# A change to a kernel

A Trainium2 kernel in raw Bass. Each change is traced through the code before it is run; then its result is given, and at the end why.

## The inputs

From the reference program:

~~~python
D_MODEL = 1024
BATCH = 1
SEQ = 2048
DEPTH = 1
DEC_BATCH = 1
DEC_SEQ = 64
PAST_LEN = 256
CHUNK = 64
N_META = 16
HEAD_DIM = 64
SWA_HEADS = 8
SWA_KV_HEADS = 2
SWA_GROUP = SWA_HEADS // SWA_KV_HEADS
WINDOW = 128
WINDOW_CHUNKS = WINDOW // CHUNK
DIFF_HEADS = 4
DIFF_V_DIM = 2 * HEAD_DIM
SWA_Q_W = SWA_HEADS * HEAD_DIM
SWA_KV_W = SWA_KV_HEADS * HEAD_DIM
DIFF_QK_W = DIFF_HEADS * 2 * HEAD_DIM
DIFF_V_W = DIFF_HEADS * DIFF_V_DIM
PROJ_W = SWA_Q_W + 2 * SWA_KV_W + 2 * DIFF_QK_W + DIFF_V_W
MIX_W = SWA_Q_W + DIFF_V_W
D_FF = -(-8 * D_MODEL // (3 * 256)) * 256
ROPE_THETA = 10000.0
NORM_EPS = 1e-6
Q_BLOCK = 128
ATTN_SCALE = HEAD_DIM ** -0.5
kernel_name = 'hymba_swa_sink_diff_attn_stream_step'
_drawn_inputs = setup_inputs
def setup_inputs(seed: int = 0) -> dict:
    key = jax.random.key(seed)
    ks = jax.random.split(key, 24)
    nrm = jax.random.normal
    f32 = jnp.float32
    swa_rows = min(WINDOW, PAST_LEN)
    return {
        'x_prompt': nrm(ks[0], (BATCH, SEQ, D_MODEL), f32),
        'x_sample': nrm(ks[1], (DEC_BATCH, DEC_SEQ, D_MODEL), f32),
        'cache_swa_k': nrm(ks[2], (DEPTH, DEC_BATCH, N_META + swa_rows, SWA_KV_HEADS, HEAD_DIM), f32),
        'cache_swa_v': nrm(ks[3], (DEPTH, DEC_BATCH, N_META + swa_rows, SWA_KV_HEADS, HEAD_DIM), f32),
        'cache_diff_k': nrm(ks[4], (DEPTH, DEC_BATCH, N_META + PAST_LEN, DIFF_HEADS, 2, HEAD_DIM), f32),
        'cache_diff_v': nrm(ks[5], (DEPTH, DEC_BATCH, N_META + PAST_LEN, DIFF_HEADS, DIFF_V_DIM), f32),
        'meta_tokens': nrm(ks[6], (N_META, D_MODEL), f32),
        'norm_mix_g': 1.0 + 0.02 * nrm(ks[7], (DEPTH, D_MODEL), f32),
        'w_in': nrm(ks[8], (DEPTH, D_MODEL, PROJ_W), f32) * D_MODEL ** -0.5,
        'attn_sinks': 0.5 * nrm(ks[9], (DEPTH, SWA_HEADS), f32),
        'lambda_q1': 0.1 * nrm(ks[10], (DEPTH, HEAD_DIM), f32),
        'lambda_k1': 0.1 * nrm(ks[11], (DEPTH, HEAD_DIM), f32),
        'lambda_q2': 0.1 * nrm(ks[12], (DEPTH, HEAD_DIM), f32),
        'lambda_k2': 0.1 * nrm(ks[13], (DEPTH, HEAD_DIM), f32),
        'subln_g': 1.0 + 0.02 * nrm(ks[14], (DEPTH, DIFF_V_DIM), f32),
        'w_out': nrm(ks[15], (DEPTH, MIX_W, D_MODEL), f32) * MIX_W ** -0.5,
        'norm_ffn_g': 1.0 + 0.02 * nrm(ks[16], (DEPTH, D_MODEL), f32),
        'w_gate': nrm(ks[17], (DEPTH, D_MODEL, D_FF), f32) * D_MODEL ** -0.5,
        'w_up': nrm(ks[18], (DEPTH, D_MODEL, D_FF), f32) * D_MODEL ** -0.5,
        'w_down': nrm(ks[19], (DEPTH, D_FF, D_MODEL), f32) * D_FF ** -0.5,
        'final_norm_g': 1.0 + 0.02 * nrm(ks[20], (D_MODEL,), f32),
    }
def setup_inputs(seed=0):
    import zlib
    import numpy as np
    out = dict(_drawn_inputs(seed))
    spreads = {}
    factors = {'attn_sinks': 26.12,
     'lambda_q1': 8.0,
     'subln_g': 5.259,
     'norm_ffn_g': 4.312,
     'final_norm_g': 8.667}
    for name, (base, spread) in spreads.items():
        noise = np.random.default_rng([zlib.crc32(name.encode()), seed]).standard_normal(out[name].shape)
        drawn = base * np.exp(spread * noise) if base else spread * noise
        out[name] = __import__('jax').numpy.asarray(drawn.astype(out[name].dtype))
    for name, factor in factors.items():
        out[name] = (out[name] * factor).astype(out[name].dtype)
    return out
~~~

## The kernel

This version passes the check below. Parts that the changes do not touch are left out, as marked.

~~~python
import math
from contextlib import ExitStack
import numpy as np
import concourse.bass as bass
from concourse import mybir
f32 = mybir.dt.float32
f16 = mybir.dt.float16
bf16 = mybir.dt.bfloat16
i32 = mybir.dt.int32
ACT = mybir.ActivationFunctionType
ALU = mybir.AluOpType
AX = mybir.AxisListType
RMAX = bass.bass_isa.ReduceOp.max
P = 128
D = 1024
KC = D // P
SEQ = 2048
# ... lines 18 to 21 left out
HS = 8
KVS = 2
GRP = HS // KVS
HDIF = 4
HC = 2 * HDIF
# ... lines 27 to 32 left out
NT = SEQ // P
TS = NT
NTT = NT + 1
C_QA, C_KA, C_VA, C_QD, C_KD, C_VD = 0, 512, 640, 768, 1280, 1792
NQ = HS + HC
# ... lines 38 to 40 left out
NKT = NT + 4
# ... lines 42 to 158 left out
def phase_project(g, WH, WL, K1, VH, VL, MW):
    nc, dram = g.nc, g.dram
    with ExitStack() as ctx:
# ... lines 162 to 167 left out
        KN = g.sb("k_split", [P, HC, P], f16, ctx)
# ... lines 169 to 172 left out
        QO = g.sb("qT_hi_hi", [P, HS, P], f16, ctx)
        QT = [g.ps(f"qT_ps{n}", [P, HS * P], f16, ctx) for n in range(2)]
# ... lines 175 to 177 left out
        KT = g.ps("kT_ps", [P, HC * P], f16, ctx)
# ... lines 179 to 196 left out
        with nc.Block() as block:
            @block.sync
            def _(sp):
# ... lines 200 to 209 left out
                def store(i, last):
# ... lines 211 to 219 left out
                    m = slice(DEC, DEC + META)
# ... lines 221 to 231 left out
                def store_q1(i):
                    row, *n = (reg(x) for x in (i * P, 2 * i + 3, 2 * i + 4))
                    for part in range(2):
                        sp.wait_ge(qt_out, n[part])
                        sp.sem_inc(sp_turns, 1)
                        sp.dma_start(g.q1[bass.ds(row, P), HS * P * part:HS * P * (part + 1)],
# ... lines 238 to 240 left out
                def load_cached():
                    sp.wait_ge(lo_ok, NTT)
                    sp.wait_ge(scanned, 3 * NT)
                    for n, (at, rows) in enumerate(((0, P), (P, P), (2 * P, META))):
                        for name, a, b in (("cache_diff_k", 0, HC * HD), ("cache_diff_v", HC * HD, D)):
# ... lines 246 to 278 left out
                sp.wait_ge(stored, STORES * NT + 16 * (9 + n))
# ... lines 280 to 304 left out
            def _(dve):
# ... lines 306 to 336 left out
                def q_lo(i, part, first):
# ... lines 338 to 340 left out
                    h = slice(HS * part, HS * part + HS)
                    c = (C_QA, C_QD)[part]
                    nc.vector.scalar_tensor_tensor(QL[:, h, :], Z[:, c:c + HS * HD].rearrange("p (h d) -> p h d", d=HD), col(S_A),
# ... lines 344 to 378 left out
                for n in range(3):
                    dve.wait_ge(cache_in[n], 32)
                    dve.wait_ge(kt_ok, NTT + n)
                    split_lo(NTT + n, cached[n][:, 0:HC * HD], cached[n][:, HC * HD:D])
            @block.scalar
            def _(act):
# ... lines 385 to 409 left out
                def q_hi(i, part, first):
# ... lines 411 to 415 left out
                    nc.scalar.activation(QH[:, HS * part:HS * part + HS, :].rearrange("p h (r d) -> p h r d", r=2),
                                         Z[:, c:c + HS * HD].rearrange("p (h d) -> p h d", d=HD).unsqueeze(2)
                                         .broadcast_to([P, HS, 2, HD]), ACT.Copy, scale=col(S_A)).then_inc(qh_ok, 1)
                def qT_out(i, part):
                    act.wait_ge(qt_ok, 2 * i + part + 1)
                    act.wait_ge(q1_stored, 16 * (2 * i + part) + 16)
                    nc.scalar.activation(QO[:, :, :], QT[part][:, :].rearrange("p (h n) -> p h n", h=HS),
                                         ACT.Copy).then_inc(qt_out, 1)
                def kT_out(i):
                    act.wait_ge(kt_ok, i + 1)
                    nc.scalar.activation(K1[:, :, bass.ds(i * P, P)], KT[:, :].rearrange("p (h n) -> p h n", h=HC),
# ... lines 427 to 456 left out
                kT_out(NT)
                for part in range(2):
                    qT_out(NT, part)
                for n in range(3):
# ... lines 461 to 463 left out
                    split_hi(NTT + n, cached[n][:, 0:HC * HD], cached[n][:, HC * HD:D])
                    kT_out(NTT + n)
            @block.tensor
            def _(pe):
# ... lines 468 to 477 left out
                def k_transposes(i):
                    pe.wait_ge(kv_lo, i + 1)
                    pe.wait_ge(kt_out, i + 1)
                    for h in range(HC):
                        last = nc.tensor.transpose(KT[:, h * P:(h + 1) * P], KN[:, h, :], g.ident[:, :])
                    last.then_inc(kt_ok, 1)
                def q_transposes(i):
                    for part in range(2):
                        pe.wait_ge(qh_ok, 2 * i + part + 1)
                        pe.wait_ge(qt_out, 2 * i + part + 1)
                        for h in range(HS):
                            last = nc.tensor.transpose(QT[part][:, h * P:(h + 1) * P], QH[:, HS * part + h, :], g.ident[:, :])
                        last.then_inc(qt_ok, 1)
                def product(i, b, k, first):
# ... lines 492 to 498 left out
                    c = slice(384 * k, 384 * (k + 1))
# ... lines 500 to 519 left out
                k_transposes(NT)
                q_transposes(NT)
                for n in range(1, 4):
                    k_transposes(NT + n)
# ... lines 524 to 526 left out
    before = {0: {0: 1, 1: 1, 2: 2}, 1: {0: 2, 1: 3, 2: 3}}[b][w]
    return ((i - b) // 2) * 3 + before
def row_tiles(eng, body):
    body(0, 0, True, False)
    with eng.Fori(1, NT - 1, 2) as i:
        body(i, 1, False, False)
        body(i + 1, 0, False, False)
    body(NT - 1, 1, False, False)
    body(NT, 0, False, True)
def phase_window(g):
    nc, dram = g.nc, g.dram
    with ExitStack() as ctx:
        NW = NT + 4
        W_S, W_CW, W_CM = NT + 1, NT + 2, NT + 3
# ... lines 541 to 546 left out
        QL = g.sb("wq_lo_max", [P, HS, HD + 2], f16, ctx)
        Q1 = [g.sb(f"wqT_hi_hi{n}", [P, HS, P], f16, ctx) for n in range(2)]
        Q2 = [g.sb(f"wqT_lo_max{n}", [HD + 2, HS, P], f16, ctx) for n in range(2)]
# ... lines 550 to 552 left out
        SINK = g.sb("sinks", [P, HS], f32, ctx)
        MX = g.sb("wrow_max", [P, HS], f32, ctx)
        MU = g.sb("wrow_max_used", [P, 3, HS], f32, ctx)
        SX = [g.sb(f"wsink_exps{n}", [P, 2, HS], f32, ctx) for n in range(2)]
        DN = g.sb("wden", [P, 4, GRP], f32, ctx)
        AO = [g.sb(f"wout{n}", [P, HS * HD], f32, ctx) for n in range(2)]
        TQ = g.ps("wqT_ps", [P, HS * P], f16, ctx)
        MP = [g.ps(f"wmax_ps{n}", [P, 512], f32, ctx) for n in range(2)]
        SP = [g.ps(f"ws_ps{n}", [P, 512], f32, ctx) for n in range(3)]
# ... lines 562 to 565 left out
        q_in = [s("q_in0"), s("q_in1")]
# ... lines 567 to 583 left out
        with nc.Block() as block:
            @block.sync
            def _(sp):
                sp.dma_start(KR[:, 1:NT + 2, :], g.scr[:, :].rearrange("(t p) c -> p t c", p=P)).then_inc(kv_in, 16)
                sp.dma_start(SINK[:, :], dram["attn_sinks"].broadcast_to([P, HS])).then_inc(kv_in, 16)
# ... lines 589 to 593 left out
                def load(i, b):
# ... lines 595 to 599 left out
                    sp.dma_start(Q1[b][:, :, :].rearrange("p h n -> p (h n)"), g.q1[bass.ds(row, P), 0:HS * P]).then_inc(q_in[b], 16)
# ... lines 601 to 603 left out
                    sp.dma_start(QL[:, :, 0:HD], g.ql[bass.ds(row, P), 0:HS * HD].rearrange("p (h d) -> p h d", d=HD))\
                        .then_inc(q_in[b], 16)
                load(0, 0)
                def store(i, b):
                    row = i * P if isinstance(i, int) else sp.snap(i * P)
                    sp.wait_ge(o_out, 2 * i + 2)
                    sp.dma_start(g.mix[bass.ds(row, P), 0:HS * HD], AO[b][:, :]).then_inc(stored[b], 16)
# ... lines 611 to 616 left out
                store(NT, 0)
                sp.wait_ge(stored[0], 16 * (NT // 2 + 1))
                sp.wait_ge(stored[1], 16 * (NT // 2))
# ... lines 620 to 631 left out
            def _(dve):
# ... lines 633 to 670 left out
                def p_lo(i, u):
                    v = slice(0, HD) if u % 3 == 1 else slice(0, P)
                    dve.wait_ge(e_ok, 6 * i + u + 1)
                    nc.vector.tensor_tensor(PL[u][:, :, v], PF[u][:, :, v], PH[u][:, :, v], ALU.subtract).then_inc(pl_ok, 1)
                def normalise(i, b, j, first):
# ... lines 676 to 680 left out
                    h = slice(GRP * j, GRP * j + GRP)
# ... lines 682 to 724 left out
                normalise(NT, 0, 1, False)
            @block.scalar
            def _(act):
# ... lines 728 to 738 left out
                def q2T_out(i, b):
                    act.wait_ge(t2_ok, i + 1)
                    nc.scalar.activation(Q2[b][:, :, :], TQ[0:HD + 2, :].rearrange("p (h n) -> p h n", h=HS), ACT.Copy).then_inc(q2_out, 1)
# ... lines 742 to 744 left out
                def exps(i, u, first):
# ... lines 746 to 749 left out
                    parts = {0: ((slice(HD, HD + META), slice(0, P)),),
                             1: ((slice(HD, P), slice(0, HD)),),
                             2: ((slice(0, HD), slice(0, P)), (slice(HD, P), slice(HD, P)))}[u % 3]
# ... lines 753 to 773 left out
            def _(pe):
# ... lines 775 to 783 left out
                def q2T(i):
# ... lines 785 to 787 left out
                    for h in range(HS):
                        last = nc.tensor.transpose(TQ[0:HD + 2, h * P:(h + 1) * P], QL[:, h, :], g.ident[:, :])
                    last.then_inc(t2_ok, 1)
                def row_max(i, b, rounds=range(4)):
                    own, before, meta = key_tiles(i)
                    if 0 in rounds:
                        pe.wait_ge(q_in[b], 32 * x_count(i, b))
                    for r in rounds:
                        if not (isinstance(i, int) and i == 0 and r == 0):
                            pe.wait_ge(red_ok, 4 * i + r - 1)
                        for n in range(2):
                            h, o = 2 * r + n, 208 * n
                            k = SK[:, h // GRP, :]
                            for a, w, c in ((0, HD, before * P + HD), (HD, META, meta * P + HD), (HD + META, P, own * P)):
                                last = nc.tensor.matmul(MP[r % 2][:, o + a:o + a + w], Q1[b][:, h, :], k[:, bass.ds(c, w)],
                                                        start=True, stop=True)
                        last.then_inc(mx_ok, 1)
                def scores(i, b, u, first):
                    j = u // 3
                    if not first:
                        pe.wait_ge(e_ok, 6 * i + u - 2)
                    if u == 0:
                        pe.wait_ge(q2_out, i + 1)
                    t = unit_tile(i, u)
                    h = slice(GRP * j, GRP * j + GRP)
                    nc.tensor.matmul(SP[u % 3][:, :], SK[:, j, bass.ds(t * P, P)], Q1[b][:, h, :], start=True, stop=False)
                    nc.tensor.matmul(SP[u % 3][:, :], SK2[:, j, bass.ds(t * P, P)], Q2[b][:, h, :],
                                     start=False, stop=True).then_inc(s_ok, 1)
                def values(i, u, first):
                    j = u // 3
                    pe.wait_ge(pl_ok, 6 * i + u + 1)
                    if u % 3 == 0 and not first:
                        pe.wait_ge(o_out, 2 * i + j - 1)
                    t = unit_tile(i, u)
                    for h in range(GRP):
                        out = OP[j][:, h * SVW:(h + 1) * SVW]
                        lead = u % 3 == 0 and h == 0
                        nc.tensor.matmul(out, PH[u][:, h, :], vt(SVH, t, j), start=lead, stop=False, skip_group_check=True)
                        nc.tensor.matmul(out, PH[u][:, h, :], vt(SVL, t, j), start=False, stop=False, skip_group_check=True)
                        last = nc.tensor.matmul(out, PL[u][:, h, :], vt(SVH, t, j), start=False, stop=u % 3 == 2,
                                                skip_group_check=True)
                    last.then_inc(av_ok, 1)
                pe.wait_ge(k2_ok, 1)
                row_max(0, 0)
                q2T(0)
                scores(0, 0, 0, True)
                scores(0, 0, 1, True)
                def step(i, b, first, last):
                    for u in range(6):
                        if u < 4:
                            scores(i, b, u + 2, first and u + 2 < 3)
                        if not last:
                            if u == 1:
                                row_max(i + 1, 1 - b, (0, 1))
                            if u == 2:
                                row_max(i + 1, 1 - b, (2, 3))
                            if u == 4:
                                q2T(i + 1)
                            if u == 5:
                                scores(i + 1, 1 - b, 0, False)
                        values(i, u, first)
                    if not last:
                        scores(i + 1, 1 - b, 1, False)
                row_tiles(pe, step)
LAG = 3
RING = 5
# ... lines 854 to 859 stand in the diff
            k, g, c, kind, blocks, rows, parts, cols, buf)
class Group:
    def __init__(self, index, stage, n, h):
        self.index, self.stage, self.n, self.h = index, stage, n, h
        self.frame = n < NT // 4
        self.tile0, self.nq = (4 * n, 4) if self.frame else (TS, 1)
        self.slots = n + 2 if self.frame else 1
class Piece:
    def __init__(self, g, c, runs, outs, cost):
        self.g, self.c, self.runs, self.outs, self.cost = g, c, runs, outs, cost
def unit_shapes(gr):
    every = slice(0, P)
    t0 = gr.tile0
    if gr.frame:
        yield "meta", [(TS, 0, 0, 4)], slice(DEC, DEC + META), ((slice(DEC, DEC + META), slice(0, P)),), 4 * P
        for t in range(t0):
            yield "full", [(t, 0, 0, 4)], every, ((every, slice(0, P)),), 4 * P
        yield "diag", [(t0 + j, j * P, j, 1) for j in range(4)], every, ((every, slice(CH, P)), (slice(0, CH), slice(0, CH))), 4 * P
        yield "full", [(t0, 0, 1, 3), (t0 + 2, 3 * P, 3, 1)], every, ((every, slice(0, P)),), 4 * P
        yield "full", [(t0 + 1, 0, 2, 2)], every, ((every, slice(0, P)),), 2 * P
    else:
        yield "full", [(NT + 1, 0, 0, 1)], every, ((every, slice(0, P)),), P
        yield "full", [(NT + 2, 0, 0, 1)], every, ((every, slice(0, P)),), P
        yield "cached", [(NT + 3, 0, 0, 1)], slice(0, META), ((slice(0, META), slice(0, P)),), P
        yield "new", [(TS, 0, 0, 1)], slice(0, DEC), ((slice(0, DEC), slice(0, P)),), P
def max_pieces(gr):
    t0, n = gr.tile0 * P, gr.n
    for c in range(2):
        if not gr.frame:
            yield Piece(gr, c, [(0, 0, (NT + 1) * P, PAST + META), (0, PAST + META, TS * P, DEC)],
                        [(slice(0, P), [0, PAST + META + DEC], 0, 1, 0)], 0.5)
            continue
        for m in range(n):
            for q in range(4):
                yield Piece(gr, c, [(q, 0, 512 * m, 512)], [(slice(0, P), [0, 512], q, 1, m)], 0.7)
        for a, b in ((0, 3), (1, 2)):
            wa, wb = a * P + CH, b * P + CH
            yield Piece(gr, c, [(a, 0, t0, wa), (b, wa, t0, wb)],
                        [(slice(0, P), [0, wa], a, 1, n), (slice(0, P), [wa, wa + wb], b, 1, n)], 0.9)
        w = META + CH
        runs = []
        for q in range(4):
            runs += [(q, w * q, TS * P + DEC, META), (q, w * q + META, t0 + q * P + CH, CH)]
# ... lines 903 to 909 stand in the diff
        ring = special = 0
        self.prev, self.by_pool, self.lo_count, lo = [], [], [], [0, 0]
        for gr in self.groups:
            self.first.append(len(self.units))
            for c in range(2):
                fulls = 0
                for kind, blocks, rows, parts, cols in unit_shapes(gr):
                    k = len(self.units)
                    if kind == "full":
                        buf = ("full", ring % RING)
                        ring += 1
                    else:
                        buf = (kind, (2 * gr.index + c) % 2)
                    self.units.append(Unit(k, gr, c, kind, blocks, rows, parts, cols, buf))
                    self.prev.append(users.get(buf))
                    users[buf] = k
                    wide = gr.frame and kind == "full" and len(blocks) == 1 and cols == 4 * P
                    pool = wide and fulls % 4 in POOL_FULL
                    fulls += wide
                    self.by_pool.append(pool)
                    lo[pool] += 1
                    self.lo_count.append(lo[pool])
                self.last[gr.index, c] = len(self.units) - 1
        self.K = len(self.units)
        self.first.append(self.K)
        self.stage_first = [self.first[4 * s] for s in range(len(order))] + [self.K]
        self.pieces = [list(max_pieces(gr)) for gr in self.groups]
        self.place_pieces()
    def place_pieces(self):
        w = [0.35 if u.cols == P else 1.4 for u in self.units]
        T = [0.0]
        for x in w:
            T.append(T[-1] + x)
        todo = [p for g in self.pieces[1:] for p in g]
        cum, total = [], 0.0
        for g in self.pieces[1:]:
            total += sum(p.cost for p in g)
            cum.append(total)
        self.at = [[] for _ in range(self.K)]
        done, i = 0.0, 0
        target = 0.0
        for k in range(self.K):
            slope = 0.0
            for g in range(1, len(self.groups)):
                end = self.first[g] - 6
                if end >= k and self.release(self.groups[g].stage) <= end:
                    slope = max(slope, (cum[g - 1] - done) / (T[end + 1] - T[k]))
            target = max(target, done) + slope * w[k]
            while i < len(todo):
                p = todo[i]
                must = self.first[p.g.index] - 6 <= k
                if not must and (done + p.cost / 2 > target or self.release(p.g.stage) > k):
                    break
                self.at[k].append(p)
                done += p.cost
                i += 1
# ... lines 966 to 971 left out
            held[seq % 2] = ("piece", piece_no)
            piece_no, seq = piece_no + 1, seq + 1
        self.q2_bank, self.q2_before = {}, {}
        def transposes(g):
            nonlocal seq
            self.q2_bank[g], self.q2_before[g] = seq % 2, held[seq % 2]
            held[seq % 2] = ("q2", g)
            seq += 1
        transposes(0)
        for k in range(self.K):
            for p in self.at[k]:
                p.no, p.bank, p.before = piece_no, seq % 2, held[seq % 2]
                held[seq % 2] = ("piece", piece_no)
                piece_no, seq = piece_no + 1, seq + 1
            if k + 4 in self.first[1:-1]:
                transposes(self.first.index(k + 4))
        for g in self.pieces:
            g[-1].group_end = max(p.no for p in g)
    def release(self, stage):
        return 0 if stage < 2 else self.stage_first[stage - 1] + 4
    def starts(self, k):
        return self.first.index(k) if k in self.first[1:-1] else None
def phase_differential(g, K1, VH, VL):
    nc, dram = g.nc, g.dram
    plan = DiffPlan()
    units, groups, K = plan.units, plan.groups, plan.K
    with ExitStack() as ctx:
        K2 = g.sb("kT_hi_max", [HD + 2, HC, NKT * P], f16, ctx)
        CM = g.sb("max_row_const", [2, P], f16, ctx)
        QL = [g.sb(f"dq_lo_max{n}", [P, 4, HC, HD + 2], f16, ctx) for n in range(2)]
        Q1 = [g.sb(f"dqT_hi_hi{n}", [P, HC, 4 * P], f16, ctx) for n in range(2)]
        Q2 = [g.sb(f"dqT_lo_max{n}", [HD + 2, 2, 4 * P], f16, ctx) for n in range(2)]
        sizes = {("full", n): 4 * P for n in range(RING)}
        sizes |= {(kind, n): 4 * P for kind in ("meta", "diag") for n in range(2)}
        sizes |= {(kind, n): P for kind in ("cached", "new") for n in range(2)}
        PF = {b: g.sb(f"dp_{b[0]}{b[1]}", [P, w], f32, ctx) for b, w in sizes.items()}
        PH = {b: g.sb(f"dp_hi_{b[0]}{b[1]}", [P, w], f16, ctx) for b, w in sizes.items()}
        PL = {b: g.sb(f"dp_lo_{b[0]}{b[1]}", [P, w], f16, ctx) for b, w in sizes.items()}
        MP_ = g.sb("drow_max_parts", [P, AHEAD, 4, 2, NPIECE_SLOTS], f32, ctx)
        MX = [g.sb(f"drow_max{n}", [P, 4, 2], f32, ctx) for n in range(2)]
        RD = g.sb("dden", [P, 3, 4], f32, ctx)
        O1 = g.sb("dfirst", [P, 4, VD], f32, ctx)
        OD = [g.sb(f"ddiff{n}", [P, 4, VD], f32, ctx) for n in range(2)]
        SQ = g.sb("dsquares", [P, 4, VD], f32, ctx)
        RS = [g.sb(f"dstats{n}", [P, 3, 4], f32, ctx) for n in range(2)]
        CO = g.sb("dconsts", [P, 8], f32, ctx)
        WB = [g.sb(f"w_out_scan{n}", [P, D], f32, ctx) for n in range(2)]
        MB = [g.ps(f"dmax_ps{n}", [P, 512], f32, ctx) for n in range(2)]
        SP = [g.ps(f"ds_ps{n}", [P, 512], f32, ctx) for n in range(2)]
        OP = [g.ps(f"do_ps{c}", [P, 2, 512], f32, ctx) for c in range(2)]
        SC = g.SC
        col = lambda c: SC[:, c:c + 1]
        s = lambda n: g.sem("d_" + n)
        (mrow_ok, zero_ok, t2_ok, q2_out, mx_ok, red_ok, m_ok, m_step, s_ok, e_ok, pl_ok, pool_lo_ok, av_ok, r_step, o_out,
         sq_ok, ss_ok, ms_ok, rs_ok, f_ok, const_ok, wo_scanned) = (s(n) for n in (
             "max_rows_const", "zero", "q2T", "q2_out", "max_ps", "reduced", "max", "max_step", "scores", "exp", "p_lo",
# ... lines 1028 to 1036 stand in the diff
        n_stages = len(plan.stage_first) - 1
        q_loads = lambda stage: 16 * sum(groups[4 * x].nq for x in range(stage + 1) if (x - stage) % 2 == 0)
        scan_at = {plan.first[4 * (n_stages - 1) + m // 2] + 16 + 8 * (m % 2): m for m in range(KC)}
        ratio_at = {plan.last[gr.index, c] + LAG + 1: (gr, c) for gr in groups for c in range(2)}
        square_sum_at = {plan.last[gr.index, 1] + LAG + 3: gr for gr in groups}
        scale_at = {plan.last[gr.index, 1] + LAG + 5: gr for gr in groups}
        END = K + LAG + 6
# ... lines 1044 to 1055 stand in the diff
                        r = (gr.tile0 + q) * P
                        sp.dma_start(QL[stage % 2][:, q, :, 0:HD], g.ql[r:r + P, HS * HD:].rearrange("p (h d) -> p h d", d=HD))\
# ... lines 1058 to 1073 stand in the diff
                    sp.dma_start(g.mix[r:r + gr.nq * P, c:c + VD].rearrange("(q p) c -> p q c", p=P),
                                 OD[gr.index % 2][:, 0:gr.nq, :]).then_inc(stored[gr.index % 2], 16)
                for stage in range(n_stages):
                    for h in range(HDIF):
                        if h == HDIF - 1 and stage + 2 < n_stages:
                            sp.wait_ge(s_ok, plan.stage_first[stage + 1])
                            load_q1(stage + 2)
                            sp.wait_ge(t2_ok, 4 * stage + 4)
                            load_ql(stage + 2)
                        if stage == n_stages - 1:
                            for m in (2 * h, 2 * h + 1):
                                if m > 1:
                                    sp.wait_ge(wo_scanned, m - 1)
                                sp.dma_start(WB[m % 2][:, :], w_out[m * P:(m + 1) * P, :]).then_inc(wo_in[m % 2], 16)
                        store(groups[4 * stage + h])
                for x in range(2):
                    sp.wait_ge(stored[x], 16 * len(groups) // 2)
            @block.gpsimd
            def _(pool):
                pool.wait_ge(zero_ok, 5)
                def p_lo(u):
                    pool.wait_ge(e_ok, u.k + 1)
                    r = u.rows
                    nc.gpsimd.tensor_tensor(PL[u.buf][r, 0:u.cols], PF[u.buf][r, 0:u.cols], PH[u.buf][r, 0:u.cols],
                                            ALU.subtract).then_inc(pool_lo_ok, 1)
                def squares(gr):
                    pool.wait_ge(o_out, 2 * gr.index + 2)
                    if gr.index:
                        pool.wait_ge(ss_ok, gr.index)
                    v = OD[gr.index % 2][:, 0:gr.nq, :]
                    nc.gpsimd.tensor_tensor(SQ[:, 0:gr.nq, :], v, v, ALU.mult).then_inc(sq_ok, 1)
                def scale(gr):
                    x, q = gr.index % 2, slice(0, gr.nq)
                    pool.wait_ge(ms_ok, gr.index + 1)
                    nc.gpsimd.tensor_tensor(RS[x][:, 2, q], RS[x][:, 1, q], CO[:, 4:4 + gr.nq], ALU.pow).then_inc(rs_ok, 1)
                    pool.wait_ge(rs_ok, gr.index + 1)
                    nc.gpsimd.tensor_tensor(OD[x][:, q, :], OD[x][:, q, :],
                                            RS[x][:, 2, q].unsqueeze(2).broadcast_to([P, gr.nq, VD]), ALU.mult).then_inc(f_ok, 1)
                for k in range(END):
                    if k < K and plan.by_pool[k]:
                        p_lo(units[k])
                    if k in ratio_at and ratio_at[k][1] == 1:
                        squares(ratio_at[k][0])
                    if k in scale_at:
                        scale(scale_at[k])
            @block.vector
            def _(dve):
                nc.vector.memset(CM[:, :], MROW).then_inc(mrow_ok, 1)
                nc.vector.memset(CO[:, 4:8], -0.5).then_inc(zero_ok, 1)
                for n in range(2):
                    for buf in (PF, PH):
                        nc.vector.memset(buf["diag", n][CH:P, :].rearrange("p (j n) -> p j n", n=P)[:, :, 0:CH], 0.0)\
                            .then_inc(zero_ok, 1)
                nc.vector.tensor_scalar(CO[:, 0:1], col(S_A), col(S_A), EPS, ALU.mult, ALU.mult).then_inc(const_ok, 1)
                def reduce_piece(p):
                    dve.wait_ge(mx_ok, p.no + 1)
# ... lines 1130 to 1138 left out
                def maxima(gr):
                    q, hc, Q = slice(0, gr.nq), slice(2 * gr.h, 2 * gr.h + 2), QL[gr.stage % 2]
# ... lines 1141 to 1145 left out
                    if gr.stage > 1:
                        dve.wait_ge(t2_ok, 4 * gr.stage - 4)
# ... lines 1148 to 1150 left out
                    for n in range(gr.nq):
# ... lines 1152 to 1159 left out
                def ratio(gr, c):
                    x = gr.index % 2
                    per, banks = min(2, gr.nq), (gr.nq + 1) // 2
                    dve.wait_ge(av_ok, plan.last[gr.index, c] + 1)
                    O = OP[c][:, 0:banks, 0:per * VW].rearrange("p b (q e) -> p b q e", q=per)
                    R = [RD[:, n, 0:gr.nq].rearrange("p (b q) -> p b q", b=banks) for n in range(3)]
# ... lines 1166 to 1168 left out
                    if c == 0:
                        dve.wait_ge(o_out, 2 * gr.index)
                        nc.vector.tensor_tensor(O1[:, 0:gr.nq, :].rearrange("p (b q) e -> p b q e", b=banks), O[:, :, :, 0:VD],
                                                R[0].unsqueeze(3).broadcast_to(wide), ALU.mult).then_inc(o_out, 1)
                        return
                    nc.vector.tensor_scalar(RD[:, 2, 0:gr.nq], RD[:, 1, 0:gr.nq], col(S_LAM), None, ALU.mult).then_inc(r_step, 1)
# ... lines 1175 to 1178 left out
                    for q in range(gr.nq):
# ... lines 1180 to 1182 left out
                def square_sum(gr):
                    x, q = gr.index % 2, slice(0, gr.nq)
# ... lines 1185 to 1194 left out
                maxima(groups[0])
                dve.wait_ge(const_ok, 1)
                dve.wait_ge(zero_ok, 5)
                for k in range(END):
# ... lines 1199 to 1203 left out
                    if nxt is not None:
                        maxima(groups[nxt])
# ... lines 1206 to 1208 left out
                        square_sum(square_sum_at[k])
                    if k in scan_at:
                        scan_w_out(scan_at[k])
            @block.scalar
            def _(act):
                def q2T_out(gr):
                    act.wait_ge(t2_ok, gr.index + 1)
                    if gr.index > 1:
                        act.wait_ge(s_ok, plan.first[gr.index - 1])
                    src = MB[plan.q2_bank[gr.index]][0:HD + 2, 0:gr.nq * P].bitcast(f16).rearrange("p (c n) -> p c n", c=2)
                    nc.scalar.activation(Q2[gr.index % 2][:, :, 0:gr.nq * P], src, ACT.Copy).then_inc(q2_out, 1)
                def exps(u):
                    act.wait_ge(s_ok, u.k + 1)
                    if plan.prev[u.k] is not None:
                        act.wait_ge(av_ok, plan.prev[u.k] + 1)
                    for dst in (PH, PF):
                        for rows, n in u.parts:
                            view = lambda T: T[rows, 0:u.cols].rearrange("p (j n) -> p j n", n=P)[:, :, n]
                            last = nc.scalar.activation(view(dst[u.buf]), view(SP[u.k % 2]), ACT.Exp,
                                                        scale=SC[rows, S_SC:S_SC + 1])
                    last.then_inc(e_ok, 1)
                act.wait_ge(zero_ok, 5)
                q2T_out(groups[0])
                for k in range(K):
                    exps(units[k])
                    nxt = plan.starts(k + 3)
                    if nxt is not None:
                        q2T_out(groups[nxt])
            @block.tensor
            def _(pe):
                def bank_free(before):
                    if before is not None:
                        kind, n = before
                        pe.wait_ge(red_ok if kind == "piece" else q2_out, n + 1)
                def max_piece(p):
                    bank_free(p.before)
                    hc = 2 * p.g.h + p.c
                    for q, at, key, w in p.runs:
                        last = nc.tensor.matmul(MB[p.bank][:, at:at + w], Q1[p.g.stage % 2][:, hc, q * P:(q + 1) * P],
                                                K1[:, hc, key:key + w], start=True, stop=True)
                    last.then_inc(mx_ok, 1)
                def q2T(gr):
                    pe.wait_ge(m_ok, gr.index + 1)
                    pe.wait_ge(ql_in[gr.stage % 2], q_loads(gr.stage))
                    bank_free(plan.q2_before[gr.index])
                    out = MB[plan.q2_bank[gr.index]][:, :].bitcast(f16)
                    for c in range(2):
                        for q in range(gr.nq):
                            last = nc.tensor.transpose(out[0:HD + 2, (c * gr.nq + q) * P:(c * gr.nq + q + 1) * P],
                                                       QL[gr.stage % 2][:, q, 2 * gr.h + c, :], g.ident[:, :])
                    last.then_inc(t2_ok, 1)
                def scores(u):
                    if u.k > 1:
                        pe.wait_ge(e_ok, u.k - 1)
                    gr = u.g
                    if u.k == plan.first[gr.index]:
# ... lines 1265 to 1272 stand in the diff
                        nc.tensor.matmul(out, K1[:, hc, t * P:(t + 1) * P], Q1[gr.stage % 2][:, hc, q * P:(q + n) * P],
                                         start=True, stop=False)
                        last = nc.tensor.matmul(out, K2[:, hc, t * P:(t + 1) * P], Q2[gr.index % 2][:, u.c, q * P:(q + n) * P],
                                                start=False, stop=True)
                    last.then_inc(s_ok, 1)
                def values(u):
                    pe.wait_ge(pool_lo_ok if plan.by_pool[u.k] else pl_ok, plan.lo_count[u.k])
                    gr = u.g
                    first = u.k == plan.first[gr.index] or u.k - 1 == plan.last[gr.index, 0]
                    if first and gr.index:
                        pe.wait_ge(o_out, 2 * gr.index - 1 + u.c)
                    r = u.rows
                    for t, at, q0, n in u.blocks:
                        for q in range(q0, q0 + n):
                            out = OP[u.c][:, q // 2, (q % 2) * VW:(q % 2 + 1) * VW]
                            ph, pl = (B[u.buf][r, at + (q - q0) * P:at + (q - q0 + 1) * P] for B in (PH, PL))
                            lead = first and q % 2 == 0
                            nc.tensor.matmul(out, ph, vt(VH, t, gr.h, r), start=lead, stop=False, skip_group_check=True)
                            nc.tensor.matmul(out, ph, vt(VL, t, gr.h, r), start=False, stop=False, skip_group_check=True)
# ... lines 1292 to 1304 stand in the diff
                    for p in plan.at[k] if k < K else ():
                        if p.g.stage > seen:
                            seen = p.g.stage
                            pe.wait_ge(q_in[seen % 2], q_loads(seen))
                        max_piece(p)
                    nxt = plan.starts(k + 4)
                    if nxt is not None:
                        q2T(groups[nxt])
                    if k >= LAG:
                        values(units[k - LAG])
def phase_scales(g, WO, WOL, MW, GF):
    nc, dram = g.nc, g.dram
    with ExitStack() as ctx:
        W32 = g.sb("wout32", [P, KC, D], f32, ctx)
        SG, SO = (g.sb(n, [P, 1], f32, ctx) for n in ("gain_sub", "gain_sub_scaled"))
        TI = g.sb("tmp_int2", [P, 4], i32, ctx)
        MA = g.sb("max_parts", [P, 4], f32, ctx)
        MB = g.sb("max_everywhere", [P, 4], f32, ctx)
        EX = g.sb("exponents", [P, 4], f32, ctx)
        s = lambda n: g.sem("o0_" + n)
        w_k = [s(f"chunk_in{k}") for k in range(KC)]
        small_in, local, everywhere, step, scales_ok, hi_ok = (
            s(n) for n in ("small_in", "max_local", "max_all", "dve_step", "scales", "hi"))
        SC = g.SC
        col = lambda c: SC[:, c:c + 1]
        scale = lambda k: col(S_O) if k < KC // 2 else SO[:, 0:1]
        with nc.Block() as block:
            @block.sync
            def _(sp):
                sp.dma_start(SG[:, :], dram["subln_g"]).then_inc(small_in, 16)
                sp.dma_start(GF[:, :], dram["norm_ffn_g"]).then_inc(small_in, 16)
                for k in range(KC):
                    sp.dma_start(W32[:, k, :], dram["w_out"][0, k * P:(k + 1) * P, :]).then_inc(w_k[k], 16)
            @block.gpsimd
            def _(pool):
                pool.wait_ge(local, 1)
                nc.gpsimd.partition_all_reduce(MB[:, :], MA[:, :], P, RMAX).then_inc(everywhere, 1)
            @block.vector
            def _(dve):
                link = Chain(dve, step)
                dve.wait_ge(small_in, 32)
                link(nc.vector.tensor_scalar(SG[:, :], SG[:, :], 1.0 - LAM_INIT, None, ALU.mult))
                link(nc.vector.tensor_scalar(g.MO[:, 2 * KC:4 * KC], g.MO[:, 2 * KC:4 * KC], SG[:, :], None, ALU.mult))
                link(nc.vector.tensor_reduce(MA[:, 0:1], g.MO[:, :], AX.X, ALU.max, apply_absolute_value=True))
                mw = MW[:, :].rearrange("p (i w) -> p i w", w=3)
                link(nc.vector.tensor_reduce(MA[:, 1:2], mw[:, :, 0:2], AX.XY, ALU.max))
                link(nc.vector.tensor_reduce(MA[:, 2:3], mw[:, :, 2:3], AX.XY, ALU.max))
                nc.vector.tensor_reduce(MA[:, 3:4], GF[:, :], AX.X, ALU.max, apply_absolute_value=True).then_inc(local, 1)
                dve.wait_ge(everywhere, 1)
                exponent(nc, link, EX[:, :], TI[:, :], MB[:, :])
                link(nc.vector.tensor_scalar(EX[:, :], EX[:, :], 30.0, 220.0, ALU.max, ALU.min))
                E_o, E_gu, E_d, E_g = (EX[:, n:n + 1] for n in range(4))
                pow2(nc, link, col(S_O), col(S_F0), col(S_T), TI[:, 0:1], E_o, -1.0, 265.0)
                pow2(nc, link, col(S_OD), col(S_F2), col(S_T), TI[:, 0:1], col(S_F0), -1.0, 245.0)
                link(nc.vector.tensor_tensor(col(S_F2), col(S_F0), col(S_F1), ALU.add))
                pow2(nc, link, col(S_OA), col(S_F2), col(S_T), TI[:, 0:1], col(S_F2), -1.0, 381.0)
                link(nc.vector.tensor_tensor(SO[:, 0:1], SG[:, :], col(S_O), ALU.mult))
                dve.sem_inc(scales_ok, 1)
                link(nc.vector.tensor_tensor(col(S_F3), E_g, E_gu, ALU.add))
                pow2(nc, link, col(S_G), col(S_F4), col(S_T), TI[:, 0:1], col(S_F3), -1.0, 393.0)
                pow2(nc, link, col(S_GI), col(S_F5), col(S_T), TI[:, 0:1], col(S_F4), -1.0, 246.0)
                pow2(nc, link, col(S_ACT), col(S_F6), col(S_T), TI[:, 0:1], col(S_F3), -2.0, 626.0)
                link(nc.vector.tensor_tensor(col(S_F5), col(S_F5), col(S_F6), ALU.add))
# ... lines 1368 to 1383 left out
def phase_output(g, WO, WOL, H, N2):
    nc, dram = g.nc, g.dram
    with ExitStack() as ctx:
# ... lines 1387 to 1404 left out
        half = slice(0, D // 2), slice(D // 2, D)
        with nc.Block() as block:
# ... lines 1407 to 1435 left out
            def _(dve):
# ... lines 1437 to 1479 left out
                norm_lo(NT)
                n2_lo_out(NT)
            @block.scalar
            def _(act):
# ... lines 1484 to 1521 left out
                norm_hi(NT)
                n2_hi_out(NT)
            @block.tensor
            def _(pe):
# ... lines 1526 to 1563 left out
                normT(NT)
# ... lines 1565 to 1570 left out
def phase_ffn(g, H, N2, GF):
    nc, dram = g.nc, g.dram
    with ExitStack() as ctx:
# ... lines 1574 to 1604 left out
        with nc.Block() as block:
            @block.sync
            def _(sp):
                with sp.Fori(0, PAIRS) as i:
                    c, r0, r1, n = (sp.snap(x) for x in (i * (2 * P), i * (2 * P), i * (2 * P) + P, KC * i + 1))
                    sp.wait_ge(gu_lo, n)
                    for half in range(2):
                        for w in range(2):
                            k = slice(KC // 2 * half, KC // 2 * (half + 1))
# ... lines 1614 to 1620 left out
                for t in range(NTT):
                    sp.wait_ge(n_ok, t + 1)
                    if t < NT:
# ... lines 1624 to 1639 left out
            def _(dve):
# ... lines 1641 to 1655 left out
                def act_lo(i, t, f):
                    dve.wait_ge(ah_ok[f], TB * i + t + 1)
                    v = slice(t * TBW, (t + 1) * TBW)
                    nc.vector.tensor_tensor(AL[:, f, v], AF[f][:, :], AH[:, f, v], ALU.subtract).then_inc(al_ok, 1)
                def add(i, t, n):
                    dve.wait_ge(y_ok, YS * i + 2 * t + n + 2)
                    rows = P if t < NT else DEC
# ... lines 1663 to 1740 left out
            def _(pe):
                pe.sem_inc(y_ok, 1)
                def gate_up(i, t, f):
                    pe.wait_ge(mul_ok[f], TB * i + t + 1)
                    for w in range(2):
                        for k in range(KC):
                            c = slice(f * P, (f + 1) * P)
# ... lines 1748 to 1753 left out
                def down(i, t, n, bank, rows):
                    out = YP[bank][0:rows, :]
                    c = slice(n * 512, (n + 1) * 512)
# ... lines 1757 to 1762 left out
                def step(i, last):
# ... lines 1764 to 1775 left out
                    for a, z in ((1, whole), (whole, NT // 2)):
# ... lines 1777 to 1784 left out
                    for n in range(2):
                        pe.wait_ge(h_ok, YS * i + 2 * NT + n - 2)
                        down(i, NT, n, n, DEC)
                steps(pe, step)
def build(nc, dram):
    g = Prog(nc, dram, ExitStack())
    with g.ctx:
# ... lines 1792 to 1796 left out
        g.q1 = nc.dram_tensor("qT_scratch", (NTT * P, NQ * P), f16).ap()
# ... lines 1798 to 1801 left out
        with ExitStack() as att:
            nk, nv = HC * NKT * P, NKT * HDIF * VW
            KV = g.sb("keys_values", [P, nk + 2 * nv], f16, att)
            K1 = KV[:, 0:nk].rearrange("p (h n) -> p h n", h=HC)
# ... lines 1806 to 1824 left out
_OUT = [("y_prompt", (SEQ, D), (1, SEQ, D)), ("y_sample", (DEC, D), (1, DEC, D)),
        ("p_swa_k", (META + WIN, KVS * HD), (1, 1, META + WIN, KVS, HD)),
        ("p_swa_v", (META + WIN, KVS * HD), (1, 1, META + WIN, KVS, HD)),
        ("p_diff_k", (META + SEQ, HC * HD), (1, 1, META + SEQ, HDIF, 2, HD)),
# ... lines 1829 to 1831 left out
        ("s_diff_k", (DEC, HC * HD), (1, 1, DEC, HDIF, 2, HD)),
# ... lines 1833 to 1864 left out
~~~

## The check

Each version is built for the chip and then run in the instruction-level simulator with its race detector on. The run must end, and the outputs must be finite and agree with the reference within bounds. A version can fail by a data race, a semaphore race, a deadlock, NaN or inf, wrong values, a read of memory that it has not written, or a refusal by the build. The simulator fills memory that was never written with NaN and refuses most reads of bytes that still belong to an earlier tile.

## Change 1, to the kernel above

~~~diff
--- before.py
+++ after.py
@@ -854,6 +854,7 @@
 NPIECE_SLOTS = 6
 AHEAD = 8
 POOL_FULL = (0, 1, 2)
+STAGE_ORDER = (0, 1, 2, NT // 4, 3)
 class Unit:
     def __init__(self, k, g, c, kind, blocks, rows, parts, cols, buf):
         self.k, self.g, self.c, self.kind, self.blocks, self.rows, self.parts, self.cols, self.buf = (
@@ -903,7 +904,7 @@
         yield Piece(gr, c, runs, [(slice(0, CH), [0, META], 0, 4, n + 1), (slice(CH, P), [0, w], 0, 4, n + 1)], 0.8)
 class DiffPlan:
     def __init__(self):
-        order = [NT // 4] + list(range(NT // 4))
+        order = STAGE_ORDER
         self.groups = [Group(4 * s + h, s, n, h) for s, n in enumerate(order) for h in range(HDIF)]
         self.units, self.first, self.last = [], [], {}
         users = {}
@@ -1028,9 +1029,10 @@
              "pool_p_lo", "av", "recip_step", "o_out", "squares", "square_sum", "mean_square", "rstd", "normed", "consts",
              "w_out_scanned"))
         stored = [s("stored0"), s("stored1")]
+        q_first = s("q1_first_head_in")
         q_in = [s(f"q1_in{n}") for n in range(2)]
         ql_in = [s(f"ql_in{n}") for n in range(2)]
-        k2_in = [s(f"k2_in{n}") for n in range(3)]
+        k2_in = [s(f"k2_in{n}") for n in range(NT // 4)]
         wo_in = [s(f"w_out_in{n}") for n in range(2)]
         vt = lambda V, t, h, rows: V[rows, (t * HDIF + h) * VW:(t * HDIF + h + 1) * VW]
         w_out = dram["w_out"].rearrange("a m d -> (a m) d")
@@ -1044,12 +1046,13 @@
         with nc.Block() as block:
             @block.sync
             def _(sp):
-                def load_q1(stage):
+                def load_q1(stage, heads=slice(0, HC), done=None):
                     gr = groups[4 * stage]
                     for q in range(gr.nq):
                         r = (gr.tile0 + q) * P
-                        sp.dma_start(Q1[stage % 2][:, :, q * P:(q + 1) * P],
-                                     g.q1[r:r + P, HS * P:].rearrange("p (h n) -> p h n", n=P)).then_inc(q_in[stage % 2], 16)
+                        sp.dma_start(Q1[stage % 2][:, heads, q * P:(q + 1) * P],
+                                     g.q1[r:r + P, (HS + heads.start) * P:(HS + heads.stop) * P].rearrange("p (h n) -> p h n", n=P))\
+                            .then_inc(done or q_in[stage % 2], 16)
                 def load_ql(stage):
                     gr = groups[4 * stage]
                     for q in range(gr.nq):
@@ -1058,16 +1061,18 @@
                             .then_inc(ql_in[stage % 2], 16)
                 def copy_keys(n, a, b):
                     sp.dma_start(K2[0:HD, :, a * P:b * P], K1[0:HD, :, a * P:b * P]).then_inc(k2_in[n], 16)
-                load_q1(0)
+                load_q1(0, slice(0, 2), q_first)
+                copy_keys(0, NT, NKT)
                 load_ql(0)
-                copy_keys(0, NT, NKT)
+                copy_keys(0, 0, 4)
                 sp.wait_ge(mrow_ok, 1)
                 sp.dma_start(K2[HD:HD + 2, :, :].rearrange("p h n -> p (h n)").rearrange("p (m n) -> p m n", n=P),
                              CM[:, :].unsqueeze(1).broadcast_to([2, HC * NKT, P])).then_inc(k2_in[0], 16)
+                load_q1(0, slice(2, HC))
                 load_q1(1)
                 load_ql(1)
-                copy_keys(1, 0, 4)
-                copy_keys(2, 4, NT)
+                for n in range(1, NT // 4):
+                    copy_keys(n, 4 * n, 4 * n + 4)
                 def store(gr):
                     sp.wait_ge(f_ok, gr.index + 1)
                     r, c = gr.tile0 * P, HS * HD + gr.h * VD
@@ -1265,8 +1270,8 @@
                         pe.wait_ge(q2_out, gr.index + 1)
                     if u.k in plan.stage_first:
                         stage = plan.stage_first.index(u.k)
-                        if stage < 3:
-                            pe.wait_ge(k2_in[stage], 32 if stage == 0 else 16)
+                        if gr.frame:
+                            pe.wait_ge(k2_in[gr.n], 48 if gr.n == 0 else 16)
                     hc = 2 * gr.h + u.c
                     for t, at, q, n in u.blocks:
                         out = SP[u.k % 2][:, at:at + n * P]
@@ -1292,13 +1297,13 @@
                             last = nc.tensor.matmul(out, pl, vt(VH, t, gr.h, r), start=False,
                                                     stop=u.k == plan.last[gr.index, u.c], skip_group_check=True)
                     last.then_inc(av_ok, 1)
-                pe.wait_ge(q_in[0], q_loads(0))
+                pe.wait_ge(q_first, 16 * groups[0].nq)
                 for p in plan.pieces[0]:
                     max_piece(p)
                 q2T(groups[0])
                 scores(units[0])
                 scores(units[1])
-                seen = 0
+                seen = -1
                 for k in range(K + LAG):
                     if k + 2 < K:
                         scores(units[k + 2])
~~~

### Trace

1. Hunks in order.
 - `STAGE_ORDER = (0, 1, 2, NT // 4, 3)` is a new constant. With NT = 16 it is (0, 1, 2, 4, 3).
 - `order = STAGE_ORDER` moves the sample stage from first to fourth. It alters stage parity, group indices and piece placement.
 - `q_first` is a new semaphore, and `k2_in` grows from 3 to 4.
 - `load_q1` gains a head range and a target semaphore.
 - SP prologue: heads 0-1 go first on `q_first`; K2 tiles 16-19 and 0-3 plus the CM rows go on `k2_in[0]`; heads 2-7 go on `q_in[0]`; K2 tiles 4-7, 8-11 and 12-15 go on `k2_in[1..3]`.
 - `scores` waits on `k2_in[gr.n]` for frame stages only.
 - The PE prologue waits on `q_first`, and `seen = -1`.

2. Plan numbers. Frame n=0 yields meta, diag, full, full per c, so 8 units per group. n=1 gives 16, n=2 gives 24, the sample 8, n=3 gives 32. `stage_first` = [0, 32, 96, 192, 224, 352]. NT is defined above the constant, and `enumerate` and `len` accept a tuple.

3. Operands of the split load. Destination `Q1[0][:, 0:2, q*P:(q+1)*P]` is [128, 2, 128]; the source columns are 8·128 to 10·128, again 2·128. The second call covers columns 10·128 to 16·128, six heads. The default gives 8·128 to 16·128, the old whole range. Both are SBUF-from-DRAM copies of one dtype. `done or q_in[...]` picks `q_first` provided the semaphore object is truthy; nothing printed makes it otherwise.

4. Can PE read Q1 heads before they land? `pe.wait_ge(q_first, 16 * groups[0].nq)` is 64, and four DMAs add 16 each: the full sum. Group 0 has hc 0 and 1, exactly those heads. The Trainium skill's DMA page says an intermediate count tells nothing about which bytes landed; 64 is the total here, with no fifth incrementer.
 Group 1 uses hc 2 and 3. Its pieces come from `plan.at[k]`, with "must" at k = first[1]-6 = 2. The first piece has stage 0 > -1, so PE waits for `q_in[0]` at `q_loads(0)` = 64. Group 1's scores start when k+2 = 8, after that wait. With `seen = 0` it would have been skipped; the -1 closes this.

5. Later Q1 counts. Stage 1: `q_in[1]` 64. Stage 2: 64+64 = 128. Stage 3, the sample with nq = 1: 64+16 = 80. Stage 4: 192. Each load of stage s+2 follows `sp.wait_ge(s_ok, plan.stage_first[stage + 1])`, so PE has already passed its wait for stage s; no wait can be met by a later load's increments. The heads 2-7 load may be in flight while PE reads heads 0-1, but head h starts at element 512h, so the ranges (below 1024, from 1024) are disjoint.

6. QL. `load_ql(0)` gives 64, which `q2T(groups[0])` awaits on `ql_in[0]`. The stage 3 load follows t2_ok 8, after all stage 1 transposes; its count is 80. The DVE guard `t2_ok, 4 * gr.stage - 4` protects the max columns from stage-2 reuse at any order.

7. K2. Is each tile present before use? Stage 0 waits for 48 = tiles 16-19, tiles 0-3, CM rows. n=0 reads TS = 16 and tiles 0-3: covered. Stage 1 waits for `k2_in[1]` = 16 and reads 0-7 and 16. Stage 2 adds 8-11. Stage 3 is not a frame and waits for nothing new; its tiles are 17, 18, 19 and 16, which PE's stage 0 wait covered. Stage 4 waits for `k2_in[3]` and reads up to 15. The CM DMA writes rows 64-65 of every tile and is in the 48. The local `stage` is now unused, harmlessly.

8. Prologue stall? SP's only wait there is `mrow_ok`, raised by DVE's first memset. PE's first scores wait for k2_in[0] 48 and q2_out 1, both reachable without anything later on PE.

9. Can the exp buffers lock? `scores(k+2)` waits for exps(k), which waits for values(prev[k]); PE has issued values up to k-4 by then. Full ring: five fulls back is at least 5 units. Meta, diag, cached and new use `(2 * gr.index + c) % 2` = c, so their previous user is at least 8 units back. All satisfy prev ≤ k-4, across the 24→8→32 changes too.

10. Release of pieces against SP's loads. release(2) = 36, with load_q1(2) behind f_ok 3 and s_ok 32. Group 2 ends at unit 23, scaled at k = 31, while PE at 36 has issued score 38. release(3) = 100: group 6 ends at 79, s_ok 96. release(4) = 196: group 10 ends at 167, s_ok 192; the last stage-4 group-16 slot is first[16]-6 = 218 ≥ 196. So no `must` piece precedes its release. At k = 196 a burst of delayed pieces is likely; two alternating banks with `bank_free` only slow it, since ratio for group 11 at DVE k = 195 needs values(191), issued at PE k = 194. The reducer's own order within k is in lines left out.

11. Partial maxima. `MP_` holds AHEAD = 8 groups. Stages 0 and 1 are eight groups, released at 0. A stage 2 group overwrites stage 0's slots from k = 36, when stage 0's maxima are over; group 12 on slot 4 comes at k ≥ 100, group 16 on slot 0 at k ≥ 196, again past the old user. Slots needed: n=3 gives 5 ≤ 6. The slot index expression is not printed.

12. PSUM OP. Group 0 now uses four q values: `lead = first and q % 2 == 0` starts both banks. The PSUM page says a first matmul's start clears the bits over the whole bank for the quadrants written, so q=1 and q=3 with start=False overwrite. The meta unit (rows 64-79) covers all q first. A sample group touches bank 0 only; group 16 leads both banks anew after the o_out wait.

13. Zeros and OD. diag is used in the very first group: act waits for `zero_ok` 5 (one constant plus four memsets) before any exp, and DVE and Pool wait for it too. Does OD reuse jam around the sample? Group 13's reuse of OD[1] needs group 11's store, which SP reaches after s_ok 192 and t2_ok 12, both long past. Final stored totals: 20 groups, 160 each. The DVE-side wait for it is left out.

14. w_out scan: the last stage is still n=3, first[16] = 224, scans from 240. SP must first store group 15, scaled at 223+8 = 231: reached before 240, and square_sum at 229 is earlier in DVE order.

15. Weighing: every new wait equals the full sum of its increments, and the reorder keeps group lengths, parity and reuse distances legal. The riskiest new access is PE reading Q1 heads 2-7 of stage 0, closed by `seen = -1` with `pe.wait_ge(q_in[seen % 2], q_loads(seen))`; next the sample's K2 tiles, closed by the 48 at stage 0. Residual risk sits in left-out DVE lines that might assume the sample comes first. The forecast is a pass.

Verdict before the run: it passes the check (chance of passing: 88 in 100).

### Result

The version passed the check. It also gave the right result on a Trainium2 chip.

## Why change 1 passed

A near version failed with a semaphore race:

~~~text
SemaphoreRace: SP (I-4424) increments semaphore 124:d_q1_in0 from 64 to 80 and is not ordered after PE (I-8189)'s wait for it >= 64, which can be met by SP (I-4412) (incremented it to 16), SP (I-4413) (incremented it to 32), SP (I-4414) (incremented it to 48), SP (I-4415) (incremented it to 64) and also by SP (I-4413) (incremented it to 32), SP (I-4414) (incremented it to 48), SP (I-4415) (incremented it to 64) and this update: on hardware the wait may pass after either.
~~~

From that version to this one:

~~~diff
--- before.py
+++ after.py
@@ -1030,4 +1030,5 @@
              "w_out_scanned"))
         stored = [s("stored0"), s("stored1")]
+        q_first = s("q1_first_head_in")
         q_in = [s(f"q1_in{n}") for n in range(2)]
         ql_in = [s(f"ql_in{n}") for n in range(2)]
@@ -1038,5 +1039,4 @@
         n_stages = len(plan.stage_first) - 1
         q_loads = lambda stage: 16 * sum(groups[4 * x].nq for x in range(stage + 1) if (x - stage) % 2 == 0)
-        q1_loads = lambda stage: q_loads(stage) + (0 if stage % 2 else 16 * groups[0].nq)
         scan_at = {plan.first[4 * (n_stages - 1) + m // 2] + 16 + 8 * (m % 2): m for m in range(KC)}
         ratio_at = {plan.last[gr.index, c] + LAG + 1: (gr, c) for gr in groups for c in range(2)}
@@ -1047,5 +1047,5 @@
             @block.sync
             def _(sp):
-                def load_q1(stage, heads=slice(0, HC)):
+                def load_q1(stage, heads=slice(0, HC), done=None):
                     gr = groups[4 * stage]
                     for q in range(gr.nq):
@@ -1053,5 +1053,5 @@
                         sp.dma_start(Q1[stage % 2][:, heads, q * P:(q + 1) * P],
                                      g.q1[r:r + P, (HS + heads.start) * P:(HS + heads.stop) * P].rearrange("p (h n) -> p h n", n=P))\
-                            .then_inc(q_in[stage % 2], 16)
+                            .then_inc(done or q_in[stage % 2], 16)
                 def load_ql(stage):
                     gr = groups[4 * stage]
@@ -1062,5 +1062,5 @@
                 def copy_keys(n, a, b):
                     sp.dma_start(K2[0:HD, :, a * P:b * P], K1[0:HD, :, a * P:b * P]).then_inc(k2_in[n], 16)
-                load_q1(0, slice(0, 2))
+                load_q1(0, slice(0, 2), q_first)
                 copy_keys(0, NT, NKT)
                 load_ql(0)
@@ -1298,5 +1298,5 @@
                                                     stop=u.k == plan.last[gr.index, u.c], skip_group_check=True)
                     last.then_inc(av_ok, 1)
-                pe.wait_ge(q_in[0], 16 * groups[0].nq)
+                pe.wait_ge(q_first, 16 * groups[0].nq)
                 for p in plan.pieces[0]:
                     max_piece(p)
@@ -1311,5 +1311,5 @@
                         if p.g.stage > seen:
                             seen = p.g.stage
-                            pe.wait_ge(q_in[seen % 2], q1_loads(seen))
+                            pe.wait_ge(q_in[seen % 2], q_loads(seen))
                         max_piece(p)
                     nxt = plan.starts(k + 4)
~~~

The easiest place to break is the split load of stage 0's Q1. Heads 0-1 and heads 2-7 are both in flight from SP, and PE starts `max_piece` on the first part alone. In the near version both parts incremented `q_in[0]`, and PE waited with `pe.wait_ge(q_in[0], 16 * groups[0].nq)`, i.e. 64. The message names SP (I-4424) taking `d_q1_in0` from 64 to 80. That is the fifth load, the first of heads 2-7. Between it and the first loads SP waits only on `mrow_ok`, which says nothing about PE or about the landing of the first loads. So 64 could be met with I-4424 counted in place of I-4412, before that head 0-1 load had landed.

The passing version gives the first part its own semaphore: `load_q1(0, slice(0, 2), q_first)` with `.then_inc(done or q_in[stage % 2], 16)`. Four DMAs of 16 make 64, no other DMA touches `q_first`, and PE waits for exactly 64. Heads 2-7 then bring `q_in[0]` to 64, so `q_loads(seen)` replaces `q1_loads(seen)`, which had asked for 128. `seen = -1` makes PE take that wait before group 1's first piece.

The rule is the DMA page's: DMAs in flight that share a semaphore can fill each other's count. The message applies the same rule.

The trace in hindsight. The forecast was right. Step 4 decided it: `q_first` has four increments of 16, the wait is for 64, and there is "no fifth incrementer", which is exactly what the near version had on `q_in[0]`. Step 5 closed the later loads on `q_in`. The truthiness of the semaphore in `done or` (step 3), left open, is settled by the pass, since with a fallback to `q_in[0]` nothing would increment `q_first`, and PE's wait for 64 on it would never end. Steps 10, 11 and 13 leaned partly on DVE lines left out: the reducer's order, the `MP_` slot index, and the wait on `stored`. The runs raised no fault there.

To carry over. When one load is split so that a consumer can start on the first part, check that the early wait's semaphore receives no increment from the later part unless that part is ordered after the wait or after the increments that the wait counts. Also check that the remaining part has its own full-sum wait before its first read.
